# A change to a kernel

A Trainium2 kernel in Tile. Each change is traced through the code before it is run; then its result is given, and at the end why.

## The inputs

From the reference program:

~~~python
D_MODEL = 1024
BATCH = 1
SEQ = 1024
DEPTH = 1
HEAD_DIM = 64
N_Q_HEADS = 8
N_KV_HEADS = 2
GQ = N_Q_HEADS // N_KV_HEADS
WINDOW = 128
BLOCK = 128
ROPE_THETA = 10000.0
D_A = N_Q_HEADS * HEAD_DIM
D_KV = N_KV_HEADS * HEAD_DIM
CHUNK = 128
N_GROUPS = 4
D_B = D_MODEL // 2
GROUP_W = D_B // N_GROUPS
EPS = 1e-6
NEG = -1e30
SPLIT_SIZES = [D_A, D_KV, D_KV, D_A,
               D_B, D_B, D_B,
               2 * D_MODEL]
SPLIT_IDX = [int(s) for s in np.cumsum(SPLIT_SIZES)[:-1]]
D_IN = int(sum(SPLIT_SIZES))
DEPTH_2 = 2
PLE_DIM = 256
N_MIXERS = 2
GLA_HEADS = 4
GLA_KEY_DIM = D_MODEL // 2
GLA_VAL_DIM = D_MODEL
GLA_DK = GLA_KEY_DIM // GLA_HEADS
GLA_DV = GLA_VAL_DIM // GLA_HEADS
GLA_GATE_RANK = 16
GLA_GATE_NORMALIZER = 16.0
GLA_CHUNK = 64
GLA_IN = 2 * GLA_KEY_DIM + 2 * GLA_VAL_DIM + GLA_GATE_RANK
FOX_HEADS = 16
FOX_WIDTH = D_MODEL
FOX_HD = FOX_WIDTH // FOX_HEADS
FOX_BLOCK = 128
FOX_IN = 4 * FOX_WIDTH + FOX_HEADS
N_GLA = (DEPTH_2 + 1) // 2
def setup_inputs(seed=0):
    out = dict(first_inputs(seed))
    for name, value in second_inputs(seed + 1).items():
        if name != "x":
            out[name + "_2"] = value
    return out
def setup_inputs(seed=0):
    import zlib
    import numpy as np
    out = dict(_drawn_inputs(seed))
    spreads = {}
    factors = {'g_post': 2.891,
     'sinks': 8.0,
     'ln_v_g': 7.106,
     'ln_v_b': 8.0,
     'norm_mixer_2': 2.978,
     'gla_b_a_2': 2.836,
     'gla_o_norm_2': 6.101,
     'fox_q_norm_2': 8.0,
     'fox_k_norm_2': 8.0,
     'ple_norm_2': 8.0,
     'final_norm_2': 2.728}
    for name, (base, spread) in spreads.items():
        noise = np.random.default_rng([zlib.crc32(name.encode()), seed]).standard_normal(out[name].shape)
        drawn = base * np.exp(spread * noise) if base else spread * noise
        out[name] = __import__('jax').numpy.asarray(drawn.astype(out[name].dtype))
    for name, factor in factors.items():
        out[name] = (out[name] * factor).astype(out[name].dtype)
    return out
~~~

## The kernel

This version passes the check below. Parts that the changes do not touch are left out, as marked.

~~~python
from contextlib import ExitStack
import concourse.bass as bass
import concourse.tile as tile
from concourse import mybir
from concourse._compat import with_exitstack
F32 = mybir.dt.float32
F32R = mybir.dt.float32r
I32 = mybir.dt.int32
BF16 = mybir.dt.bfloat16
AF = mybir.ActivationFunctionType
ALU = mybir.AluOpType
AX = mybir.AxisListType
T = 1024
D = 1024
NT = T // 128
EPS = 1e-6
BIG = 1e30
PASSES = ((0, 0), (0, 1), (1, 0))
C_ID, C_FREQ, C_SIGN, C_KEEP = 0, 128, 129, 130
C_FOX, C_SWA, C_TRI, C_END = 130, 258, 514, 642
DBG = {}
@with_exitstack
def tile_two_block_decoder(
    ctx: ExitStack,
    tc: tile.TileContext,
    consts, x, c, positions, w_ada, b_ada, g_pre, g_post, w_in, sinks, ln_v_g, ln_v_b, w_s, b_s,
    w_proj_a, w_proj_b, w_out, p_2, norm_mixer_2, gla_w_in_2, gla_w_a2_2, gla_b_a_2,
    gla_o_norm_2, gla_w_out_2, fox_w_in_2, fox_b_f_2, fox_q_norm_2, fox_k_norm_2, fox_w_out_2,
    ple_proj_2, ple_gate_2, ple_norm_2, final_norm_2,
    out,
):
    nc = tc.nc
    V, S, G, PE, SP = nc.vector, nc.scalar, nc.gpsimd, nc.tensor, nc.sync
    x_rows = x[0]
    out_rows = out[0]
    const = ctx.enter_context(tc.tile_pool(name="const", bufs=1))
    tiny = ctx.enter_context(tc.tile_pool(name="tiny", bufs=2))
    hT_p = ctx.enter_context(tc.tile_pool(name="hT", bufs=2))
    raw_p = ctx.enter_context(tc.tile_pool(name="raw", bufs=3))
    w_p = ctx.enter_context(tc.tile_pool(name="w", bufs=2))
    dram = ctx.enter_context(tc.tile_pool(name="dram", bufs=1, space=bass.MemoryType.DRAM))
    psB = ctx.enter_context(tc.tile_pool(name="psB", bufs=4, space=bass.MemoryType.PSUM))
    def work_pools(ph, name, n4, n2, right=(), **more):
        p = ph.enter_context(tc.tile_pool(name="wk_" + name, bufs=1, reuse_waits="tile"))
        counts = dict(k4=n4, k2=n2, **more)
        pool_of = dict.fromkeys(counts, p)
        for i, (stack, tags) in enumerate(right):
            q = stack.enter_context(tc.tile_pool(name=f"wr_{name}{i}", bufs=1, side="right", reuse_waits="tile"))
            pool_of.update(dict.fromkeys(tags, q))
        def k4(name, dt=F32, shape=(128, 1024), tag="k4"):
            return pool_of[tag].tile(list(shape), dt, tag=tag, name=name, bufs=counts[tag])
        def k2(name, dt=F32, shape=(128, 512), tag="k2"):
            return pool_of[tag].tile(list(shape), dt, tag=tag, name=name, bufs=counts[tag])
        return k4, k2
    def bankB(name="bankB"):
        return psB.tile([128, 512], F32, tag="b", name=name)
    def sub3(out, in0, hi):
        V.tensor_tensor(out, in0, hi.bitcast(F32), ALU.subtract)
    def dbg(name, ap, view=None):
        if name in DBG:
            SP.dma_start(DBG[name] if view is None else view(DBG[name]), ap)
    def rstd_of(ss, n, inv_d, name):
        v = tiny.tile([128, n], F32, name="nv", tag=f"nv{n}")
        y = tiny.tile([128, n], F32, name=name, tag=f"ny{n}")
        t = tiny.tile([128, n], F32, name="nt", tag=f"nt{n}")
        V.tensor_scalar(v, ss, inv_d, EPS, ALU.mult, ALU.add)
        V.tensor_scalar(y.bitcast(I32), v.bitcast(I32), -0.5, float(0x5F3759DF), ALU.mult, ALU.add)
        for _ in range(3):
            V.scalar_tensor_tensor(t, y, 1.0, y, ALU.mult, ALU.mult)
            V.scalar_tensor_tensor(t, t, -0.5, v, ALU.mult, ALU.mult)
            V.scalar_tensor_tensor(y, t, 1.5, y, ALU.add, ALU.mult)
        return y
    def rstd_one(E, a, b):
        v, w, y, t = (tiny.tile([128, 1], F32, name=nm, tag=nm) for nm in ("ov", "ow", "oy", "ot"))
        E.tensor_scalar(v, a, b, EPS, ALU.add, ALU.add)
        E.tensor_scalar(y.bitcast(I32), v.bitcast(I32), -0.5, float(0x5F3759DF), ALU.mult, ALU.add)
        E.tensor_scalar(w, v, -0.5, None, ALU.mult)
        for _ in range(3):
            E.tensor_scalar(t, y, y, w, ALU.mult, ALU.mult)
            E.tensor_scalar(y, t, 1.5, y, ALU.add, ALU.mult)
        return y
    def split(whl_hi, whl_lo, raw):
        S.copy(whl_hi, raw)
        G.tensor_tensor(whl_lo, raw, whl_hi.bitcast(F32), ALU.subtract)
    def load_w(parts, kt=8, w=None, k_at=0):
        if w is None:
            w = w_p.tile([128, 2, 8, 256], F32R, tag="w", name="w")
        for k0 in range(0, kt, 4):
            raw = raw_p.tile([128, 4, 256], F32, tag="raw", name="raw")
            off = 0
            for src, c0, n in parts:
                SP.dma_start(
                    raw[:, :, off:off + n],
                    src[k0 * 128:(k0 + 4) * 128, c0:c0 + n].rearrange("(k p) n -> p k n", p=128),
                )
                off += n
            ks = slice(k_at + k0, k_at + k0 + 4)
            split(w[:, 0, ks, 0:off], w[:, 1, ks, 0:off], raw[:, :, 0:off])
        return w
    def load_w512(src, c0, pools):
        ws = []
        for i in range(2):
            w = pools[i].tile([128, 2, 4, 512], F32R, tag="w", name="w512")
            for j in range(2):
                k0 = 4 * i + 2 * j
                raw = raw_p.tile([128, 2, 512], F32, tag="raw", name="raw512")
# ... lines 107 to 112 left out
    def form_b_half(ps, w, mo, m, rhs, kt=8, k_at=0):
        n = 0
        for k in range(kt):
            for a, b in PASSES:
                PE.matmul(ps, lhsT=w[:, a, k_at + k, mo:mo + m], rhs=rhs(b, k),
                          start=(n == 0), stop=(n == 3 * kt - 1))
                n += 1
    def form_a_pair(ps, w, hT, tp):
        for i in range(2):
            m = 0
            for k in range(8):
                for u, v in PASSES:
                    PE.matmul(ps[:, i * 256:(i + 1) * 256], lhsT=hT_stat(hT, 2 * tp + i, u, k), rhs=w[:, v, k, :],
                              start=(m == 0), stop=(m == 23))
                    m += 1
    def store_pair(dst, tp, c0, n, src):
        SP.dma_start(dst[2 * tp * 128:(2 * tp + 2) * 128, c0:c0 + n].rearrange("(i p) c -> p i c", p=128),
                     src.rearrange("p (i c) -> p i c", i=2))
    def hT_rhs(hT, h):
        return lambda b, k: hT[h][:, b, k, :]
    def hT_stat(hT, t, a, k):
        return hT[t // 4][:, a, k, (t % 4) * 128:(t % 4) * 128 + 128]
    def new_hT(h):
        return hT_p.tile([128, 2, 8, 512], F32R, tag="hT", name=f"hT{h}")
    def transposed(hT_half, src, gain, shift=None):
        for k in range(8):
            b = bankB("tr")
            for t in range(4):
                PE.transpose(b[:, t * 128:(t + 1) * 128], src(t, k), ident)
            hi, lo = hT_half[:, 0, k, :], hT_half[:, 1, k, :]
            if shift is None:
                S.activation(hi, b, AF.Copy, scale=gain(k))
                V.scalar_tensor_tensor(lo, b, gain(k), hi.bitcast(F32), ALU.mult, ALU.subtract)
            else:
                f = k2("hfull")
                V.tensor_scalar(f, b, gain(k), shift(k), ALU.mult, ALU.add)
                S.copy(hi, f)
                G.tensor_tensor(lo, f, hi.bitcast(F32), ALU.subtract)
    def normer(k4, junk, src):
        gain = k4("gain")
        SP.dma_start(gain, src.to_broadcast([128, D]))
        sq = tiny.tile([128, NT, 2], F32, tag="nsq", name="nsq")
        res = []
        def square(t, cc, half):
            S.activation(junk, half, AF.Square, scale=1.0 / 32, accum_out=sq[:, t, cc:cc + 1])
# ... lines 158 to 175 left out
    def filler(emit, *args):
        p = tc.cur_priority
        tc.cur_priority = p + 100000
        emit(*args)
        tc.cur_priority = p
    ph1, ph_attn = ExitStack(), ExitStack()
    k4, k2 = work_pools(ph1, "1", 15, 3, [(ph_attn, ("L", "pt"))], L=5, pt=4, th=1, olo=1, trig=2)
    rows = [raw_p.tile([128, 128], F32, tag="raw", name="rows") for _ in range(2)]
    V.memset(rows[0], 0.0)
    cols = const.tile([128, 2, 32], F32, name="cols")
    R = {}
    nrow = [0, 0]
    def add_rows(z, name, src, n):
        SP.dma_start(rows[z][nrow[z]:nrow[z] + n, :], src.rearrange("(r p) -> r p", p=128))
        R[name] = (z, nrow[z])
        nrow[z] += n
    def col(name, i=0, n=1):
        z, r0 = R[name]
        return cols[:, z, r0 + i:r0 + i + n]
    def cols_of(z):
        pt_ = bankB("pc")
        PE.transpose(pt_[:, 0:128], rows[z], ident)
        V.tensor_copy(cols[:, z, :], pt_[:, 0:32])
    cst = const.tile([128, C_KEEP], F32, name="cst")
    SP.dma_start(cst, consts[:, 0:C_KEEP])
    ident = cst[:, C_ID:C_ID + 128]
    ones = const.tile([128, 128], F32, name="ones")
# ... lines 203 to 207 left out
    def other_rows():
        V.memset(rows[1], 0.0)
        add_rows(1, "b_a", gla_b_a_2[0], 4)
        add_rows(1, "o_norm", gla_o_norm_2[0], 2)
        for nm, src in (("qg", fox_q_norm_2), ("kg", fox_k_norm_2)):
            r = nrow[1]
            SP.dma_start(rows[1][r:r + 1, 0:64], src[0:1, :])
            SP.dma_start(rows[1][r:r + 1, 64:128], src[0:1, :])
            R[nm] = (1, r)
            nrow[1] += 1
        cols_of(1)
    pp_d = [dram.tile([T, D], F32, name=f"pp{i}") for i in range(2)]
    th_d = dram.tile([16, 128, T], F32, name="th_d")
    x1_d = dram.tile([T, D], F32, name="x1_d")
    with ph1 as ph:
        psA = ph.enter_context(tc.tile_pool(name="psA1", bufs=4, space=bass.MemoryType.PSUM, reuse_waits="tile"))
        def bankA(name="bankA"):
            return psA.tile([128, 512], F32, tag="a", name=name)
        def ple_load(i):
            w = w_p.tile([128, 2, 2, 1024], F32R, tag="w", name="wpl")
            ps = []
            for h in range(2):
                pt = k4("pt", F32, (128, 4, 256))
                SP.dma_start(pt, p_2[i, 0, h * 512:(h + 1) * 512, :].rearrange("(t p) n -> p t n", p=128))
                ps.append(pt)
                raw = raw_p.tile([128, 1024], F32, tag="raw", name="rawp")
                SP.dma_start(raw, ple_proj_2[i, h * 128:(h + 1) * 128, :])
                split(w[:, 0, h, :], w[:, 1, h, :], raw)
            return w, ps
        def ple_proj(w, ps, out):
            pT = {}
            for h in range(2):
                for k in range(2):
                    b = bankB("ptr")
                    for t in range(4):
                        PE.transpose(b[:, t * 128:(t + 1) * 128], ps[h][:, t, k * 128:(k + 1) * 128], ident)
# ... lines 244 to 247 left out
            for t in range(NT):
                for n in range(2):
                    a = bankA("pp")
                    m = 0
                    for k in range(2):
# ... lines 253 to 259 left out
        c_act = const.tile([128, 8], F32, name="c_act")
# ... lines 261 to 267 left out
        scsh = const.tile([128, 2, 8], F32, name="scsh")
        accs = [k4("acc") for _ in range(2)]
        for k in range(8):
            for j in range(2):
                if j:
                    w = k4("wada", tag="trig")
                else:
                    w = raw_p.tile([128, 1024], F32, tag="raw", name="wada")
# ... lines 276 to 282 left out
        def staged(i, t):
            if i == 0:
                return stage[:, t, :]
            return more[t] if t < 5 else stage[:, t - 5, :]
        def pp_stage(i):
            def out(t, n, a):
                S.copy(staged(i, t)[:, n * 512:(n + 1) * 512], a)
                if n == 1 and i == 0 and t < 3:
                    SP.dma_start(pp_d[i][t * 128:(t + 1) * 128, :], staged(i, t))
            return out
# ... lines 293 to 298 left out
        for h in range(2):
            ss = tiny.tile([128, 4], F32, tag="ss4", name="ss4")
# ... lines 301 to 337 left out
        S.activation(sin, ang, AF.Sin, scale=cst[:, C_SIGN:C_SIGN + 1])
# ... lines 339 to 342 left out
        sink_b = const.tile([128, 8], F32, name="sink_b")
        SP.dma_start(sink_b, sinks.to_broadcast([128, 8]))
        nsink = const.tile([128, 8], F32, name="nsink")
# ... lines 346 to 349 left out
        def rotated(r):
            q = k4("rot")
            for a, b in ((0, 32), (32, 0), (64, 96), (96, 64)):
                SP.dma_start(q[a:a + 32, :], r[b:b + 32, :])
            V.tensor_tensor(r, r, cos, ALU.mult)
            V.tensor_tensor(q, q, sin, ALU.mult)
            V.tensor_tensor(r, r, q, ALU.add)
            return r
        def proj_b(w, mo, name):
            res = []
            for h in range(2):
                a = bankA(name)
                form_b_half(a, w, mo, 128, hT_rhs(hT, h))
                res.append(a)
            return res
# ... lines 365 to 413 left out
        def swa_probs(kv, n):
            j0 = 1 if n == 0 else 0
            nm = tiny.tile([128, 4], F32, tag="nm", name="nm")
            rs = tiny.tile([128, 4], F32, tag="rs", name="rs")
            es = tiny.tile([128, 4], F32, tag="es", name="es")
            Ls = []
            for hp in range(2):
                sc = bankB("sc")
                L = k2("L", tag="L")
# ... lines 423 to 472 left out
        SLEAD = 2
# ... lines 474 to 499 left out
        for tp in range(4):
            mv = tiny.tile([128, 2, 2], F32, tag="mv", name="mv")
            for i in range(2):
                st = tiny.tile([128, 6], F32, tag="st", name="st")
                V.bn_stats(st, vb[tp][:, i, :])
                V.bn_aggr(mv[:, i, :], st)
            vv = tiny.tile([128, 2], F32, tag="vv", name="vv")
# ... lines 507 to 559 left out
        wr_p = ph_w.enter_context(tc.tile_pool(name="wr", bufs=1, side="right", reuse_waits="tile"))
        accs = [k2("gacc", tag=tag) for tag in ("th", "olo")]
        for k in range(8):
            w = raw_p.tile([128, 1024], F32, tag="raw", name="wgate")
# ... lines 564 to 574 left out
        for zc in range(2):
            w = load_w([(w_in0, 768 + zc * 256, 256)])
            for i in range(2):
# ... lines 578 to 587 left out
                ya.append((hi, lo))
        mT = [new_hT(h) for h in range(2)]
        for mc in range(4):
            w = load_w([(w_proj_a[0], mc * 256, 256)], kt=4, w=None)
            load_w([(w_proj_b[0], mc * 256, 256)], kt=4, w=w, k_at=4)
            for j in range(4):
                i, h = (j % 2, j // 2) if mc == 3 else (j // 2, j % 2)
                m_ = 2 * mc + i
                sl = slice(h * 512, (h + 1) * 512)
                pa, pb = bankA("pa"), bankA("pb")
                form_b_half(pa, w, i * 128, 128, lambda b_, k: ya[k][b_][:, sl], kt=4)
                form_b_half(pb, w, i * 128, 128, lambda b_, k: yb[k][b_][:, sl], kt=4, k_at=4)
# ... lines 600 to 604 left out
                G.tensor_tensor(ta, ta, tb, ALU.add)
                S.activation(mT[h][:, 0, m_, :], ta, AF.Copy, scale=0.5)
                V.scalar_tensor_tensor(mT[h][:, 1, m_, :], ta, 0.5, mT[h][:, 0, m_, :].bitcast(F32),
                                       ALU.mult, ALU.subtract)
    def token_product(stat, wsrc, w_pools, bankA, evac):
        ws = [None, None]
        order = [(cc, t) for cc in range(2) for t in range(4)] + [(cc, t) for t in range(4, NT) for cc in range(2)]
        for cc, t in order:
            if t == 0:
                ws[cc] = load_w512(wsrc, cc * 512, w_pools[cc])
            a = bankA("tp")
            m = 0
            for k in range(8):
                for u, v in PASSES:
                    PE.matmul(a, lhsT=hT_stat(stat, t, u, k), rhs=ws[cc][k // 4][:, v, k % 4, :],
                              start=(m == 0), stop=(m == 23))
                    m += 1
            evac(cc, t, a)
    def residual_stage(name, body, w_more=None):
        with ExitStack() as ph:
            psA = ph.enter_context(tc.tile_pool(name="psA_" + name, bufs=4, space=bass.MemoryType.PSUM, reuse_waits="tile"))
            w2_p = ph.enter_context(tc.tile_pool(name="w2_" + name, bufs=1 if w_more else 2, reuse_waits="tile"))
            k4, k2 = work_pools(ph, name, 8 + bool(w_more), 5, [(ph, ("x",))], x=4)
            def bankA(name="bankA"):
                return psA.tile([128, 512], F32, tag="a", name=name)
            body([[w_p, w_more], [w_p, w2_p]] if w_more else [[w_p, w_p], [w2_p, w2_p]], k4, k2, bankA)
    def x_tiles(k4):
        return [k4("x", tag="x" if t < 4 else "k4") for t in range(NT)]
    def stage_out1(wpools, k4, k2, bankA):
        nonlocal hT
        ba, gg = k4("ba"), k4("gg")
        SP.dma_start(gg, g_post.to_broadcast([128, D]))
        SP.dma_start(ba, b_ada[:, 2048:3072].to_broadcast([128, D]))
        for n in range(2):
            sl = slice(n * 512, (n + 1) * 512)
            V.tensor_tensor(ba[:, sl], ba[:, sl], gate_ps[n], ALU.add)
        V.tensor_tensor(gg, gg, ba, ALU.mult)
        ys = x_tiles(k4)
        junk = k2("junk", BF16)
        hT, square, norm = normer(k4, junk, norm_mixer_2[0:1, :])
        ysq = const.tile([128, NT, 2], F32, name="ysq")
        def evac(cc, t, a):
            y = ys[t]
            S.activation(junk, a, AF.Square, scale=1.0 / 32, accum_out=ysq[:, t, cc:cc + 1])
            if cc == 0:
                V.tensor_copy(y[:, 0:512], a)
                return
            r = rstd_one(G, ysq[:, t, 0:1], ysq[:, t, 1:2])
            for n, src in ((1, a), (0, y[:, 0:512])):
                sl = slice(n * 512, (n + 1) * 512)
                x0 = k2("x0")
                SP.dma_start(x0, x_rows[t * 128:(t + 1) * 128, sl])
                V.scalar_tensor_tensor(y[:, sl], src, r, gg[:, sl], ALU.mult, ALU.mult)
                (V, G)[n].tensor_tensor(y[:, sl], y[:, sl], x0, ALU.add)
                square(t, n, y[:, sl])
            SP.dma_start(x1_d[t * 128:(t + 1) * 128, :], y)
            dbg("x1", y, lambda o: o[t * 128:(t + 1) * 128, :])
            norm(y, t)
        token_product(mT, w_out[0], wpools, bankA, evac)
    residual_stage("o1", stage_out1, wr_p)
    ph_w.close()
    if "stop1" in DBG:
        return
    with ExitStack() as ph:
        psA = ph.enter_context(tc.tile_pool(name="psA2", bufs=4, space=bass.MemoryType.PSUM, reuse_waits="tile"))
        k4, k2 = work_pools(ph, "2", 1, 4, [(ph, ("vt", "kd", "kc")), (ph, ("k2", "sg", "at")), (ph, ("cum", "qk", "msk"))],
                            o=8, sg=3, kd=3, kc=1, at=1, cum=4, vt=2, qk=5, msk=1)
        def bankA(name="bankA"):
            return psA.tile([128, 512], F32, tag="a", name=name)
        gw = gla_w_in_2[0]
        wa = k2("wa", F32R, (128, 8, 48))
        G.memset(wa.bitcast(F32), 0.0)
# ... lines 677 to 682 left out
        SP.dma_start(a2r[32:48, :], gla_w_a2_2[0])
        a2 = [k2("a2", F32R, (48, 512), tag="sg") for _ in range(2)]
        split(*a2, a2r)
        cums = [k4("cum", tag="cum") for _ in range(4)]
        reset = k4("reset", tag="o")
        G.memset(reset, 1.0)
        G.memset(reset.rearrange("p (n c) -> p n c", c=128)[:, :, 0:1], 0.0)
        gla_mask = k2("gla_mask", I32, (128, 128), tag="msk")
        gmf = k2("gmf", F32, (128, 128))
        SP.dma_start(gmf, consts[:, C_TRI:C_TRI + 128])
        V.tensor_copy(gla_mask, gmf)
        for h in range(2):
            sl = slice(h * 512, (h + 1) * 512)
            a = bankA("alr")
            m = 0
            for k in range(8):
                for b in range(2):
                    PE.matmul(a[0:48, :], lhsT=wa[:, k, :], rhs=hT[h][:, b, k, :], start=(m == 0), stop=(m == 15))
                    m += 1
            al = k2("alh", F32R, (48, 512), tag="kd"), k2("all", F32R, (48, 512), tag="kd")
            S.copy(al[0], a[0:48, :])
            sub3(al[1], a[0:48, :], al[0])
            for hd in range(4):
                b = bankB("la")
                for m, (u, v) in enumerate(PASSES):
                    PE.matmul(b, lhsT=a2[u][:, hd * 128:(hd + 1) * 128], rhs=al[v], start=(m == 0), stop=(m == 2))
                t = k2("ab")
                S.activation(t, b, AF.Abs, bias=col("b_a", hd))
                S.activation(t, t, AF.Exp, scale=-1.0)
                S.activation(t, t, AF.Ln, bias=1.0)
                mn = k2("mn")
                V.tensor_scalar(mn, b, col("b_a", hd), 0.0, ALU.add, ALU.min)
                V.tensor_tensor(mn, mn, t, ALU.subtract)
                V.tensor_tensor_scan(cums[hd][:, sl], reset[:, sl], mn, 0.0, ALU.mult, ALU.add)
        o_tok = [k4("o_tok", tag="o") for _ in range(NT)]
        o_ss = tiny.tile([128, 4, NT], F32, tag="o_ss", name="o_ss", bufs=1)
        IG = 1.0 / 16.0
        st = k4("state", F32, (128, 4, 256))
        val, qkk, gate, decs, w_of = {}, {}, {}, {}, {}
        def emit_v(hd, halves=(0, 1)):
            if 0 in halves:
                w_of["v"] = load_w([(gw, 1024 + hd * 256, 256)])
            w = w_of["v"]
            for h in halves:
                vt = k4("vt", F32, (128, 4, 256), tag="vt")
                for i in range(2):
                    a = bankA("gv")
                    form_a_pair(a, w, hT, 2 * h + i)
                    S.copy(vt[:, 2 * i:2 * i + 2, :].rearrange("p i c -> p (i c)"), a)
                val[hd, h] = vt
        def emit_qk_gla(hd, halves=(0, 1)):
            cum = cums[hd]
            if 0 in halves:
                w_of["qk"] = load_w([(gw, hd * 128, 128), (gw, 512 + hd * 128, 128)])
                decs[hd] = tiny.tile([128, 8], F32, tag="dec", name="dec")
            w, dec = w_of["qk"], decs[hd]
            for h in halves:
                n0, n1 = 4 * h, 4 + 3 * h
                mid, end = cum[:, 63::128], cum[:, 127::128]
                V.tensor_tensor(dec[:, n0:n1], end[:, n0:n1], mid[:, n0:n1], ALU.subtract)
                V.tensor_tensor(dec[:, n0:n1], dec[:, n0:n1], mid[:, n0 + 1:n1 + 1], ALU.add)
                sl = slice(h * 512, (h + 1) * 512)
                c3 = cum[:, sl].rearrange("p (n c) -> p n c", c=128)
                cm, e3 = k2("cm"), k2("e3")
                cm3 = cm.rearrange("p (n c) -> p n c", c=128)
                G.tensor_tensor(cm3, c3, c3[:, :, 63:64].to_broadcast([128, 4, 128]), ALU.subtract)
                nt = 4 - h
                d3 = dec.rearrange("p (n o) -> p n o", o=1)[:, 4 * h:4 * h + nt, :].to_broadcast([128, nt, 128])
                G.tensor_tensor(e3.rearrange("p (n c) -> p n c", c=128)[:, 0:nt, :], d3, cm3[:, 0:nt, :], ALU.subtract)
                q_in, k_in, kdT = (k2(nm, tag=tg) for nm, tg in (("q_in", "qk"), ("k_in", "qk"), ("kdT", "kd")))
                e1 = k2("e1")
                S.activation(e1, cm, AF.Exp, scale=IG)
                a = bankA("gq")
                form_b_half(a, w, 0, 128, hT_rhs(hT, h))
                V.scalar_tensor_tensor(q_in, a, 128.0 ** -0.5, e1, ALU.mult, ALU.mult)
                S.activation(cm, cm, AF.Exp, scale=-IG)
                S.activation(e3[:, 0:nt * 128], e3[:, 0:nt * 128], AF.Exp, scale=IG)
                a = bankA("gk")
                form_b_half(a, w, 128, 128, hT_rhs(hT, h))
                V.tensor_tensor(k_in, a, cm, ALU.mult)
                V.tensor_tensor(kdT[:, 0:nt * 128], a[:, 0:nt * 128], e3[:, 0:nt * 128], ALU.mult)
                qkk[hd, h] = q_in, k_in, kdT
                S.activation(dec[:, n0:n1], dec[:, n0:n1], AF.Exp, scale=IG)
        def emit_g(hd):
            w = load_w([(gw, 2048 + hd * 256, 256)])
            for tp in range(4):
                a = bankA("gg")
                form_a_pair(a, w, hT, tp)
                t = k2("gth", tag="sg")
                S.activation(t, a, AF.Tanh, scale=0.5)
                V.scalar_tensor_tensor(t, t, 1.0, a, ALU.add, ALU.mult)
                gate[hd, tp] = t
# ... lines 775 to 822 left out
                V.scalar_tensor_tensor(sl, sl, r[:, t:t + 1], gate[hd, n // 2][:, n % 2 * 256:(n % 2 + 1) * 256],
                                       ALU.mult, ALU.mult)
        for h in range(2):
            emit_v(0, (h,))
            emit_qk_gla(0, (h,))
        emit_g(0)
        for hd in range(4):
            if hd < 3:
                for emit in (emit_v, emit_qk_gla, emit_g):
                    filler(emit, hd + 1)
            for h in range(2):
                emit_state(hd, h)
        ogain = const.tile([128, 2], F32, name="ogain")
        V.tensor_scalar(ogain, col("o_norm", 0, 2), 0.5, None, ALU.mult)
        oT = []
        for h in range(2):
            t_ = new_hT(h)
            transposed(t_, lambda q, k: o_tok[4 * h + q][:, k * 128:(k + 1) * 128], lambda k: ogain[:, k % 2:k % 2 + 1])
            oT.append(t_)
    def stage_add(x_d, wsrc, stat, i, last):
        def body(wpools, k4, k2, bankA):
            xs = x_tiles(k4)
            for t in range(NT):
                SP.dma_start(xs[t], x_d[t * 128:(t + 1) * 128, :])
            junk = k2("junk", BF16)
            hP, square, norm = normer(k4, junk, ple_norm_2[i:i + 1, :])
            done = last(k4, junk, xs)
            def evac(cc, t, a):
                sl = slice(cc * 512, (cc + 1) * 512)
                V.tensor_tensor(xs[t][:, sl], xs[t][:, sl], a, ALU.add)
                square(t, cc, xs[t][:, sl])
                if cc == 1:
                    dbg(("x2", "x4")[i], xs[t], lambda o: o[t * 128:(t + 1) * 128, :])
                    norm(xs[t], t)
            def evac_ple(cc, t, a):
                sl = slice(cc * 512, (cc + 1) * 512)
                th = k2("pth")
                S.activation(th, a, AF.Tanh, scale=0.5)
                pv = k2("ppv")
                SP.dma_start(pv, pp_d[i][t * 128:(t + 1) * 128, sl])
                V.scalar_tensor_tensor(th, th, 1.0, pv, ALU.add, ALU.mult)
                V.scalar_tensor_tensor(xs[t][:, sl], th, 0.5, xs[t][:, sl], ALU.mult, ALU.add)
                done(cc, t)
            token_product(stat, wsrc, wpools, bankA, evac)
            token_product(hP, ple_gate_2[i], wpools, bankA, evac_ple)
        return body
    x3_d = dram.tile([T, D], F32, name="x3_d")
    def next_norm(k4, junk, xs):
        nonlocal hT
        hT, square, norm = normer(k4, junk, norm_mixer_2[1:2, :])
        def done(cc, t):
            square(t, cc, xs[t][:, cc * 512:(cc + 1) * 512])
            if cc == 1:
                SP.dma_start(x3_d[t * 128:(t + 1) * 128, :], xs[t])
                dbg("x3", xs[t], lambda o: o[t * 128:(t + 1) * 128, :])
                norm(xs[t], t)
        return done
# ... lines 880 to 882 left out
    v_d = dram.tile([T, D], F32, name="v_d")
    qn_d = dram.tile([T, D], F32, name="qn_d")
    kn_d = dram.tile([T, D], F32, name="kn_d")
    y_d = dram.tile([8, 128, T], F32, name="y_d")
    rec_d = dram.tile([16, T], F32, name="rec_d")
    o_d = dram.tile([8, 128, T], F32, name="o_d")
    g_d = dram.tile([2, 128, T], F32, name="g_d")
    c_d = dram.tile([16, T], F32, name="c_d")
    fw = fox_w_in_2[0]
    qgain = const.tile([128, 1], F32, name="qgain")
    V.tensor_scalar(qgain, col("qg"), -0.125, None, ALU.mult)
    with ExitStack() as ph:
        psA = ph.enter_context(tc.tile_pool(name="psA4", bufs=2, space=bass.MemoryType.PSUM, reuse_waits="tile"))
        psS = ph.enter_context(tc.tile_pool(name="psS", bufs=2, space=bass.MemoryType.PSUM, reuse_waits="tile"))
        k4, k2 = work_pools(ph, "4", 0, 2, [(ph, ("L3", "dn", "wf"))], L3=2, L2=2, L1=2, L0=2, st=14, cb=4, src=2, dn=3,
                            pt=6, ot=4, y=1, msk=1, wf=1)
        wf = k2("wf", F32R, (128, 8, 48), tag="wf")
        G.memset(wf.bitcast(F32), 0.0)
        wfr = raw_p.tile([128, 8, 16], F32, tag="raw", name="wfr")
        SP.dma_start(wfr, fw[:, 4096:4112].rearrange("(k p) n -> p k n", p=128))
        split(wf[:, :, 0:16], wf[:, :, 32:48], wfr)
        bf = const.tile([16, 1], F32, name="bf")
        SP.dma_start(bf, fox_b_f_2.rearrange("o h -> h o"))
        fx, ft_ = k4("fx", F32, (16, T), tag="L3"), k4("ft", F32, (16, T), tag="L3")
        for h in range(2):
            sl = slice(h * 512, (h + 1) * 512)
            a = psA.tile([128, 512], F32, tag="a", name="ff")
            m = 0
            for k in range(8):
                for b in range(2):
# ... lines 913 to 916 left out
            V.scalar_tensor_tensor(fx[:, sl], a[0:16, :], bf, lo_, ALU.add, ALU.add)
            S.activation(ft_[:, sl], fx[:, sl], AF.Abs)
            S.activation(ft_[:, sl], ft_[:, sl], AF.Exp, scale=-1.0)
            S.activation(ft_[:, sl], ft_[:, sl], AF.Ln, bias=1.0)
            V.scalar_tensor_tensor(fx[:, sl], fx[:, sl], 0.0, ft_[:, sl], ALU.min, ALU.subtract)
            V.tensor_tensor_scan(ft_[:, sl], ones[0:16, 0:1].to_broadcast([16, 512]), fx[:, sl],
                                 ft_[:, 511:512] if h else 0.0, ALU.mult, ALU.add)
        SP.dma_start(c_d, ft_)
        fox_mask = k2("fox_mask", F32, (128, 128), tag="msk")
        SP.dma_start(fox_mask, consts[:, C_FOX:C_FOX + 128])
        def emit_qk(gi):
            ws = {}
            for tps, dst, c0 in ([(tps, *d_) for tps in ((0, 1), (2, 3)) for d_ in ((qn_d, 0), (kn_d, 1024))] if gi == 0
                                 else [(range(4), qn_d, 0), (range(4), kn_d, 1024)]):
                if c0 not in ws:
                    ws[c0] = load_w([(fw, c0 + gi * 256, 256)])
                w = ws[c0]
                for tp in tps:
                    a = psA.tile([128, 512], F32, tag="a", name="fp")
                    form_a_pair(a, w, hT, tp)
                    raw, sq = k2("fraw", tag="dn"), k2("fsq", tag="dn")
                    S.copy(raw, a)
                    S.activation(sq, raw, AF.Square)
                    ss = tiny.tile([128, 8], F32, tag="fss", name="fss")
# ... lines 941 to 944 left out
                    store_pair(dst, tp, gi * 256, 256, raw)
            w = load_w([(fw, 2048 + gi * 256, 256)])
            for tp in range(4):
                a = psA.tile([128, 512], F32, tag="a", name="fv")
                form_a_pair(a, w, hT, tp)
                o = k2("fo", tag="dn")
                S.copy(o, a)
                store_pair(v_d, tp, gi * 256, 256, o)
        state = {}
        def prepare(pr):
            ks, qs, ql, vhl = {}, {}, {}, {}
            cols_ = slice(pr * 128, (pr + 1) * 128)
            def source(d_, h):
                s_ = k2("fsrc", F32, (128, 4, 128), tag="src")
                SP.dma_start(s_, d_[h * 512:(h + 1) * 512, cols_].rearrange("(t p) c -> p t c", p=128))
                return s_
            def bank(d_, h):
                s_ = source(d_, h)
                b = bankB("ftr")
                for t in range(4):
                    PE.transpose(b[:, t * 128:(t + 1) * 128], s_[:, t, :], ident)
                return b
            halves = [(slice(e * 64, e * 64 + 64), slice(64 - e * 64, 128 - e * 64)) for e in range(2)]
            kg = col("kg")
            for h in (1, 0):
                b = bank(kn_d, h)
                for e, (own, other) in enumerate(halves):
                    ks[e, h] = t = k2("ks", F32R, tag="st")
                    S.activation(t[own, :], b[own, :], AF.Copy, scale=kg[own])
# ... lines 974 to 988 left out
        def scores(pr, e, m):
# ... lines 990 to 992 left out
            if m == 3:
# ... lines 994 to 997 left out
                nm = tiny.tile([128, 8, 2], F32, tag="fnm", name="fnm")
                rs = tiny.tile([128, 8], F32, tag="frs", name="frs")
                st[e] = cb, nm, rs
            cb, nm, rs = st[e]
            n = 256 * (m + 1)
            Ls = [None, None]
            for a_ in (1, 0):
                qi = 2 * m + a_
                hq, dsl = qi // 4, slice(qi % 4 * 128, (qi % 4 + 1) * 128)
                G.tensor_tensor(cb[hq][:, dsl], cb[hq][:, dsl], fox_mask, ALU.add)
                L = k4("L", F32, (128, n), tag=f"L{m}")
                nv = n - 128 * (1 - a_)
                for p_, c0 in enumerate(range(0, n, 512)):
                    c1 = min(c0 + 512, nv if nv - c0 >= 256 else n)
                    sc = psS.tile([128, 512], F32, tag="s", name="fsc")
                    k_ = st["ks"][e, p_]
                    PE.matmul(sc[:, 0:c1 - c0], lhsT=st["qs"][e, hq][:, dsl], rhs=k_[:, 0:c1 - c0], start=True, stop=False)
                    PE.matmul(sc[:, 0:c1 - c0], lhsT=st["ql"][hq][own, dsl], rhs=k_[own, 0:c1 - c0], start=False, stop=True)
                    v1 = min(c1, nv)
                    V.tensor_tensor_reduce(L[:, c0:v1], sc[:, 0:v1 - c0], cb[p_][:, 0:v1 - c0], 1.0, 3e38, ALU.add, ALU.min,
                                           nm[:, qi, p_:p_ + 1])
                if n > 512:
                    V.tensor_tensor(nm[:, qi, 0:1], nm[:, qi, 0:1], nm[:, qi, 1:2], ALU.min)
                S.activation(L[:, 0:nv], L[:, 0:nv], AF.Exp, bias=nm[:, qi, 0:1], scale=-1.0, accum_out=rs[:, qi:qi + 1])
                Ls[a_] = L
            st["L", e, m] = Ls
        def values(pr, e, m):
# ... lines 1025 to 1030 left out
            if m % 2 == 1:
                st["ob"] = bankB("fo")
            ob = st["ob"]
            osl = ob[:, (m % 2) * 256:(m % 2 + 1) * 256]
            pts = {}
            for jj in range(m + 2):
                if jj <= m:
                    b = bankB("fpt")
                    last = jj == m
                    for i in range(2):
# ... lines 1041 to 1069 left out
        def finish(pr, e):
# ... lines 1071 to 1102 left out
            for h in range(2):
# ... lines 1104 to 1108 left out
                if pr == 6:
# ... lines 1110 to 1112 left out
                    SP.dma_start(y_d[6, :, sl], us[h])
                else:
                    SP.dma_start(o_d[pr, :, sl], us[h])
        def split_y(h, pr, y_):
            hi, lo = fT[h][:, 0, pr, :], fT[h][:, 1, pr, :]
            S.activation(hi, y_, AF.Copy, scale=0.5)
            V.scalar_tensor_tensor(lo, y_, 0.5, hi.bitcast(F32), ALU.mult, ALU.subtract)
        def emit_gates(gc):
            w = load_w([(fw, 3072 + gc * 256, 256)])
            for h in range(2):
                for i in range(2):
                    pr = 2 * gc + i
                    sl = slice(h * 512, (h + 1) * 512)
                    a = psA.tile([128, 512], F32, tag="a", name="fg")
                    form_b_half(a, w, i * 128, 128, hT_rhs(hT, h))
                    t = k2("fgt", tag="y")
                    S.activation(t, a, AF.Tanh, scale=0.5)
# ... lines 1130 to 1140 left out
        LEAD = 2
        fT = []
        for j in range(LEAD):
            scores(*steps[j])
        for i, (pr, e, m) in enumerate(steps):
            if (e, m) == (1, 3):
                if pr % 2 == 0 and pr < 6:
# ... lines 1148 to 1163 left out
    def final(k4, junk, xs):
        gg = k4("gain")
        SP.dma_start(gg, final_norm_2.rearrange("(o n) -> o n", o=1).to_broadcast([128, D]))
        sq = tiny.tile([128, NT, 2], F32, tag="nsq", name="nsq")
        def done(cc, t):
            S.activation(junk, xs[t][:, cc * 512:(cc + 1) * 512], AF.Square, scale=1.0 / 32,
                         accum_out=sq[:, t, cc:cc + 1])
            if cc == 0:
                return
            o = k4("xn")
            r = rstd_one(V, sq[:, t, 0:1], sq[:, t, 1:2])
            for n in range(2):
                sl = slice(n * 512, (n + 1) * 512)
                V.scalar_tensor_tensor(o[:, sl], xs[t][:, sl], r, gg[:, sl], ALU.mult, ALU.mult)
                SP.dma_start(out_rows[t * 128:(t + 1) * 128, sl], o[:, sl])
        return done
    residual_stage("o3", stage_add(x3_d, fox_w_out_2[0], fT, 1, final))
_INS = [
# ... lines 1182 to 1186 left out
_OUTS = [((1, 1024, 1024), "float32")]
def _constants():
# ... lines 1189 to 1200 left out
    a[:, C_FREQ] = np.tile(inv.astype(np.float32), 4)
    a[:, C_SIGN] = np.where(np.arange(128) % 64 < 32, -1.0, 1.0)
    return a
def kernel(**inputs):
# ... lines 1205 to 1211 left out
    for name in ["consts"] + _INS:
        a = _constants() if name == "consts" else _np.ascontiguousarray(inputs[name])
        arrays[f"in_{name}_dram"] = a
        args.append(nc.dram_tensor(f"in_{name}_dram", a.shape, _mybir.dt.from_np(a.dtype), kind="ExternalInput").ap())
    for i, (shape, dtype) in enumerate(_OUTS):
        dt = _mybir.dt.from_np(_np.dtype(dtype))
        args.append(nc.dram_tensor(f"out_{i}_dram", shape, dt, kind="ExternalOutput").ap())
# ... lines 1219 to 1224 left out
~~~

## The check

Each version is built for the chip and then run in the instruction-level simulator with its race detector on. The run must end, and the outputs must be finite and agree with the reference within bounds. A version can fail by a data race, a semaphore race, a deadlock, NaN or inf, wrong values, a read of memory that it has not written, or a refusal by the build. The simulator fills memory that was never written with NaN and refuses most reads of bytes that still belong to an earlier tile. Tile gives a tile its slot at its first write; tiles of one tag take their slots in the order in which the code first writes them, while other ready work may be reordered; a deadlock over slots is found when the kernel is built.

## Change 1, to the kernel above

~~~diff
--- before.py
+++ after.py
@@ -39,6 +39,7 @@
     raw_p = ctx.enter_context(tc.tile_pool(name="raw", bufs=3))
     w_p = ctx.enter_context(tc.tile_pool(name="w", bufs=2))
     dram = ctx.enter_context(tc.tile_pool(name="dram", bufs=1, space=bass.MemoryType.DRAM))
+    psA = ctx.enter_context(tc.tile_pool(name="psA", bufs=2, space=bass.MemoryType.PSUM, reuse_waits="tile"))
     psB = ctx.enter_context(tc.tile_pool(name="psB", bufs=4, space=bass.MemoryType.PSUM))
     def work_pools(ph, name, n4, n2, right=(), **more):
         p = ph.enter_context(tc.tile_pool(name="wk_" + name, bufs=1, reuse_waits="tile"))
@@ -52,6 +53,12 @@
         def k2(name, dt=F32, shape=(128, 512), tag="k2"):
             return pool_of[tag].tile(list(shape), dt, tag=tag, name=name, bufs=counts[tag])
         return k4, k2
+    turn = [0]
+    def bankA(name="bankA", tag=None):
+        if tag is None:
+            turn[0] ^= 1
+            tag = "as"[turn[0]]
+        return psA.tile([128, 512], F32, tag=tag, name=name)
     def bankB(name="bankB"):
         return psB.tile([128, 512], F32, tag="b", name=name)
     def sub3(out, in0, hi):
@@ -220,9 +227,6 @@
     th_d = dram.tile([16, 128, T], F32, name="th_d")
     x1_d = dram.tile([T, D], F32, name="x1_d")
     with ph1 as ph:
-        psA = ph.enter_context(tc.tile_pool(name="psA1", bufs=4, space=bass.MemoryType.PSUM, reuse_waits="tile"))
-        def bankA(name="bankA"):
-            return psA.tile([128, 512], F32, tag="a", name=name)
         def ple_load(i):
             w = w_p.tile([128, 2, 2, 1024], F32R, tag="w", name="wpl")
             ps = []
@@ -606,7 +610,7 @@
                 S.activation(mT[h][:, 0, m_, :], ta, AF.Copy, scale=0.5)
                 V.scalar_tensor_tensor(mT[h][:, 1, m_, :], ta, 0.5, mT[h][:, 0, m_, :].bitcast(F32),
                                        ALU.mult, ALU.subtract)
-    def token_product(stat, wsrc, w_pools, bankA, evac):
+    def token_product(stat, wsrc, w_pools, evac):
         ws = [None, None]
         order = [(cc, t) for cc in range(2) for t in range(4)] + [(cc, t) for t in range(4, NT) for cc in range(2)]
         for cc, t in order:
@@ -622,15 +626,12 @@
             evac(cc, t, a)
     def residual_stage(name, body, w_more=None):
         with ExitStack() as ph:
-            psA = ph.enter_context(tc.tile_pool(name="psA_" + name, bufs=4, space=bass.MemoryType.PSUM, reuse_waits="tile"))
             w2_p = ph.enter_context(tc.tile_pool(name="w2_" + name, bufs=1 if w_more else 2, reuse_waits="tile"))
             k4, k2 = work_pools(ph, name, 8 + bool(w_more), 5, [(ph, ("x",))], x=4)
-            def bankA(name="bankA"):
-                return psA.tile([128, 512], F32, tag="a", name=name)
-            body([[w_p, w_more], [w_p, w2_p]] if w_more else [[w_p, w_p], [w2_p, w2_p]], k4, k2, bankA)
+            body([[w_p, w_more], [w_p, w2_p]] if w_more else [[w_p, w_p], [w2_p, w2_p]], k4, k2)
     def x_tiles(k4):
         return [k4("x", tag="x" if t < 4 else "k4") for t in range(NT)]
-    def stage_out1(wpools, k4, k2, bankA):
+    def stage_out1(wpools, k4, k2):
         nonlocal hT
         ba, gg = k4("ba"), k4("gg")
         SP.dma_start(gg, g_post.to_broadcast([128, D]))
@@ -660,17 +661,14 @@
             SP.dma_start(x1_d[t * 128:(t + 1) * 128, :], y)
             dbg("x1", y, lambda o: o[t * 128:(t + 1) * 128, :])
             norm(y, t)
-        token_product(mT, w_out[0], wpools, bankA, evac)
+        token_product(mT, w_out[0], wpools, evac)
     residual_stage("o1", stage_out1, wr_p)
     ph_w.close()
     if "stop1" in DBG:
         return
     with ExitStack() as ph:
-        psA = ph.enter_context(tc.tile_pool(name="psA2", bufs=4, space=bass.MemoryType.PSUM, reuse_waits="tile"))
         k4, k2 = work_pools(ph, "2", 1, 4, [(ph, ("vt", "kd", "kc")), (ph, ("k2", "sg", "at")), (ph, ("cum", "qk", "msk"))],
                             o=8, sg=3, kd=3, kc=1, at=1, cum=4, vt=2, qk=5, msk=1)
-        def bankA(name="bankA"):
-            return psA.tile([128, 512], F32, tag="a", name=name)
         gw = gla_w_in_2[0]
         wa = k2("wa", F32R, (128, 8, 48))
         G.memset(wa.bitcast(F32), 0.0)
@@ -691,7 +689,7 @@
         gmf = k2("gmf", F32, (128, 128))
         SP.dma_start(gmf, consts[:, C_TRI:C_TRI + 128])
         V.tensor_copy(gla_mask, gmf)
-        for h in range(2):
+        def emit_decays(h):
             sl = slice(h * 512, (h + 1) * 512)
             a = bankA("alr")
             m = 0
@@ -702,18 +700,21 @@
             al = k2("alh", F32R, (48, 512), tag="kd"), k2("all", F32R, (48, 512), tag="kd")
             S.copy(al[0], a[0:48, :])
             sub3(al[1], a[0:48, :], al[0])
-            for hd in range(4):
-                b = bankB("la")
-                for m, (u, v) in enumerate(PASSES):
-                    PE.matmul(b, lhsT=a2[u][:, hd * 128:(hd + 1) * 128], rhs=al[v], start=(m == 0), stop=(m == 2))
-                t = k2("ab")
-                S.activation(t, b, AF.Abs, bias=col("b_a", hd))
+            for hp in range(2):
+                t, mn = k4("ab", tag="o"), k4("mn", tag="o")
+                for i in range(2):
+                    hd = 2 * hp + i
+                    b = bankA("la")
+                    for m, (u, v) in enumerate(PASSES):
+                        PE.matmul(b, lhsT=a2[u][:, hd * 128:(hd + 1) * 128], rhs=al[v], start=(m == 0), stop=(m == 2))
+                    S.activation(t[:, i * 512:(i + 1) * 512], b, AF.Abs, bias=col("b_a", hd))
+                    V.tensor_scalar(mn[:, i * 512:(i + 1) * 512], b, col("b_a", hd), 0.0, ALU.add, ALU.min)
                 S.activation(t, t, AF.Exp, scale=-1.0)
                 S.activation(t, t, AF.Ln, bias=1.0)
-                mn = k2("mn")
-                V.tensor_scalar(mn, b, col("b_a", hd), 0.0, ALU.add, ALU.min)
                 V.tensor_tensor(mn, mn, t, ALU.subtract)
-                V.tensor_tensor_scan(cums[hd][:, sl], reset[:, sl], mn, 0.0, ALU.mult, ALU.add)
+                for i in range(2):
+                    V.tensor_tensor_scan(cums[2 * hp + i][:, sl], reset[:, sl], mn[:, i * 512:(i + 1) * 512], 0.0,
+                                         ALU.mult, ALU.add)
         o_tok = [k4("o_tok", tag="o") for _ in range(NT)]
         o_ss = tiny.tile([128, 4, NT], F32, tag="o_ss", name="o_ss", bufs=1)
         IG = 1.0 / 16.0
@@ -823,8 +824,9 @@
                 V.scalar_tensor_tensor(sl, sl, r[:, t:t + 1], gate[hd, n // 2][:, n % 2 * 256:(n % 2 + 1) * 256],
                                        ALU.mult, ALU.mult)
         for h in range(2):
+            emit_decays(h)
             emit_v(0, (h,))
-            emit_qk_gla(0, (h,))
+        emit_qk_gla(0)
         emit_g(0)
         for hd in range(4):
             if hd < 3:
@@ -840,7 +842,7 @@
             transposed(t_, lambda q, k: o_tok[4 * h + q][:, k * 128:(k + 1) * 128], lambda k: ogain[:, k % 2:k % 2 + 1])
             oT.append(t_)
     def stage_add(x_d, wsrc, stat, i, last):
-        def body(wpools, k4, k2, bankA):
+        def body(wpools, k4, k2):
             xs = x_tiles(k4)
             for t in range(NT):
                 SP.dma_start(xs[t], x_d[t * 128:(t + 1) * 128, :])
@@ -863,8 +865,8 @@
                 V.scalar_tensor_tensor(th, th, 1.0, pv, ALU.add, ALU.mult)
                 V.scalar_tensor_tensor(xs[t][:, sl], th, 0.5, xs[t][:, sl], ALU.mult, ALU.add)
                 done(cc, t)
-            token_product(stat, wsrc, wpools, bankA, evac)
-            token_product(hP, ple_gate_2[i], wpools, bankA, evac_ple)
+            token_product(stat, wsrc, wpools, evac)
+            token_product(hP, ple_gate_2[i], wpools, evac_ple)
         return body
     x3_d = dram.tile([T, D], F32, name="x3_d")
     def next_norm(k4, junk, xs):
@@ -892,8 +894,6 @@
     qgain = const.tile([128, 1], F32, name="qgain")
     V.tensor_scalar(qgain, col("qg"), -0.125, None, ALU.mult)
     with ExitStack() as ph:
-        psA = ph.enter_context(tc.tile_pool(name="psA4", bufs=2, space=bass.MemoryType.PSUM, reuse_waits="tile"))
-        psS = ph.enter_context(tc.tile_pool(name="psS", bufs=2, space=bass.MemoryType.PSUM, reuse_waits="tile"))
         k4, k2 = work_pools(ph, "4", 0, 2, [(ph, ("L3", "dn", "wf"))], L3=2, L2=2, L1=2, L0=2, st=14, cb=4, src=2, dn=3,
                             pt=6, ot=4, y=1, msk=1, wf=1)
         wf = k2("wf", F32R, (128, 8, 48), tag="wf")
@@ -906,7 +906,7 @@
         fx, ft_ = k4("fx", F32, (16, T), tag="L3"), k4("ft", F32, (16, T), tag="L3")
         for h in range(2):
             sl = slice(h * 512, (h + 1) * 512)
-            a = psA.tile([128, 512], F32, tag="a", name="ff")
+            a = bankA(tag="a", name="ff")
             m = 0
             for k in range(8):
                 for b in range(2):
@@ -932,7 +932,7 @@
                     ws[c0] = load_w([(fw, c0 + gi * 256, 256)])
                 w = ws[c0]
                 for tp in tps:
-                    a = psA.tile([128, 512], F32, tag="a", name="fp")
+                    a = bankA(tag="a", name="fp")
                     form_a_pair(a, w, hT, tp)
                     raw, sq = k2("fraw", tag="dn"), k2("fsq", tag="dn")
                     S.copy(raw, a)
@@ -945,7 +945,7 @@
                     store_pair(dst, tp, gi * 256, 256, raw)
             w = load_w([(fw, 2048 + gi * 256, 256)])
             for tp in range(4):
-                a = psA.tile([128, 512], F32, tag="a", name="fv")
+                a = bankA(tag="a", name="fv")
                 form_a_pair(a, w, hT, tp)
                 o = k2("fo", tag="dn")
                 S.copy(o, a)
@@ -1009,7 +1009,7 @@
                 nv = n - 128 * (1 - a_)
                 for p_, c0 in enumerate(range(0, n, 512)):
                     c1 = min(c0 + 512, nv if nv - c0 >= 256 else n)
-                    sc = psS.tile([128, 512], F32, tag="s", name="fsc")
+                    sc = bankA(tag="s", name="fsc")
                     k_ = st["ks"][e, p_]
                     PE.matmul(sc[:, 0:c1 - c0], lhsT=st["qs"][e, hq][:, dsl], rhs=k_[:, 0:c1 - c0], start=True, stop=False)
                     PE.matmul(sc[:, 0:c1 - c0], lhsT=st["ql"][hq][own, dsl], rhs=k_[own, 0:c1 - c0], start=False, stop=True)
@@ -1123,7 +1123,7 @@
                 for i in range(2):
                     pr = 2 * gc + i
                     sl = slice(h * 512, (h + 1) * 512)
-                    a = psA.tile([128, 512], F32, tag="a", name="fg")
+                    a = bankA(tag="a", name="fg")
                     form_b_half(a, w, i * 128, 128, hT_rhs(hT, h))
                     t = k2("fgt", tag="y")
                     S.activation(t, a, AF.Tanh, scale=0.5)
~~~

### Trace

1. Hunks in order.
 - A pool `psA` with `bufs=2` opens beside `psB`. One `bankA(name, tag=None)` toggles `turn[0]` and picks tag "a" or "s".
 - The pools `psA1`, `psA_<name>`, `psA2`, `psA4` and `psS` go, with their local `bankA` functions.
 - `token_product`, `stage_out1` and `body` lose the `bankA` parameter.
 - The decay loop becomes `emit_decays(h)`. Bank `la` moves from `psB` to `psA`, and `ab`/`mn` move from tag `k2` (512 wide) to tag `o` (1024 wide, two heads each).
 - The start sequence is now decays and `emit_v` per half, then `emit_qk_gla(0)` over both halves.
 - Phase 4 calls `bankA(tag="a")` and `bankA(tag="s")`.

2. PSUM space. Each tile is [128, 512] fp32, or 2048 bytes, one bank. `psA` holds tags "a" and "s" at 2 each, so 4 banks, and `psB` holds 4. The sum is 8, and the Trainium skill (PSUM page) gives 8 banks per partition. Before, each phase also had 4 + 4, with phase 4 at 2 + 2 + 4. The space closes exactly.

3. Names. Does any printed caller still pass or use a removed name? `token_product(mT, w_out[0], wpools, evac)` matches `(stat, wsrc, w_pools, evac)`. The two calls in `stage_add` match too. `residual_stage` calls `body(..., k4, k2)`, and both `stage_out1` and `body` take three arguments. Inside `token_product`, `bankA("tp")` resolves to the enclosing function's single definition. `psA` is now bound once, so the closure cannot see a rebinding. Printed uses of `psS` are all replaced. Parts of `scores`, `values`, `finish` and `emit_gates` are left out, so nothing is concluded about those lines.

4. Alternation in place of a four-deep tag. Can splitting one FIFO of 4 into two FIFOs of 2 block? `proj_b` takes two successive tiles, one of each tag. `pa, pb` likewise take one each. `token_product` takes one tile at a time and evacuates it. A trip of `token_product`: tile 0 on "s", 1 on "a", 2 on "s", 3 on "a"; tile 4 needs tile 0 released by `evac`, which depends on no later bank. Where printed code holds banks, it consumes them in the order they were taken. A block would need tiles i and i+2 both held while i+4 is required for their release, and no printed line does that. `gate_ps` is made in left-out lines. It is read after `ph1` closed the old `psA1`.

5. Phase 2 fillers. `filler(emit_v, 1)` precedes `emit_state(0, h)` in code. With `vt=2` both slots are held by `val[0, 0]` and `val[0, 1]`, so four `gv` banks fill and wait for `emit_state`. If `emit_state` took `psA` banks, would it now wait behind them? In the passing code those four `gv` tiles already filled all four slots of tag "a" in code order, so an `emit_state` using that pool could not have been built. The split keeps the same four banks and the same order. The body of `emit_state` is left out; this bounds it without guessing its lines.

6. Slots of tag `o`, count 8. First writes in code order: `reset` (1); `emit_decays(0)` writes t, mn, t, mn (2 to 5); `emit_decays(1)` writes t, mn, t (6 to 8), then mn (9). Request 9 needs a free slot while `reset` is still held for the final scan, which itself reads that mn. Would request 9 be tied to `reset`'s slot? Slots come from a free pool, not a fixed rotation. The passing `final` shows it: `xs[4..7]` and the gains stay live in `k4` while eight `xn` tiles pass through what remains, which a rotation could not do. Request 9 therefore takes the slot of `emit_decays(0)`'s first t or mn. Those are released after `V.tensor_tensor(mn, mn, t, ...)` and the two scans of half 0, and neither waits on half 1.

7. `o_tok` against the temporaries. The `k4("o_tok", tag="o")` calls come before `emit_decays` runs, which looks like an inversion: eight `o_tok` holding all slots before `ab` gets one. A slot is given at the first write, and `o_tok` is a result of `emit_state`, emitted after both decay calls and `emit_g(0)`. So the order is `reset`, eight temporaries, eight `o_tok`. By then the nine earlier tiles end at the last scan, which needs no `o_tok`.

8. Decay arithmetic. hp=0 covers hd 0 and 1; hp=1 covers 2 and 3. `t[:, i * 512:(i + 1) * 512]` is written by Abs for i=0 and 1 before `S.activation(t, t, AF.Exp, ...)` reads all 1024 columns, so no unwritten bytes are read. `mn` is filled likewise before the subtraction. The scan writes `cums[2 * hp + i][:, sl]` from `mn[:, i * 512:(i + 1) * 512]`, with `reset` zero at every 128th column, so initial 0.0 is right in both halves. The operands are legal: ScalarE and VectorE may read PSUM, the outputs are fp32 in SBUF, and each VectorE op has at most one PSUM tensor input. ACT and DVE both read bank `la`. The skill's PSUM page warns that even two reads of one bank collide, and Tile serializes same-bank pairs of two engines within a tensor.

9. Half ordering. For h=0, `emit_qk_gla` reads `mid[:, n0 + 1:n1 + 1]`, that is mid 1 to 4, and mid 4 is column 575, in half 1 of `cum`. If the halves were still interleaved, this would read `cums` before the half 1 scan. The new loop ends with `emit_decays(1)` and `emit_v(0, (1,))`, and only then comes `emit_qk_gla(0)`. For h=1, mid 5 to 7 and `end` 4 to 6 are also written.

10. Other tags.
 - `kd=3`: alh, all of half 0, alh of half 1, then all of half 1 reuses a half 0 slot after its `la` matmuls; `kdT` twice follows.
 - `sg=3`: `a2` keeps two until `emit_decays(1)`, before any `gth`.
 - `k2=4`: `wa` stays until the half 1 `alr` matmuls, which do not depend on `cm`, `e3` or `e1`.
 - `qk=5`: four are taken for head 0.
 - `w` has 2 slots: v, then qk; `emit_g` waits for v, which ends with `emit_v(0, (1,))`.
 None of these loops back on itself.

11. Python scope. `emit_decays` assigns its own `m`, `t`, `b`, `a`, `al` and `sl`, and reads `hT`, `wa`, `a2`, `reset` and `cums`, all bound before its first call; `hT` is rebound only later by `next_norm`.

12. Phase 4. Tag "a" serves `ff`, `fp`, `fv` and `fg`, and tag "s" serves `fsc`, two banks each as in `psA4` and `psS`. The explicit tag leaves `turn` alone. Score tiles and filler projections therefore stay in separate queues.

13. Weighing. No printed line leads to a failure. The riskiest new access is the ninth `o` tile, needed while `reset` is live; it is closed by the scans of half 0 that free its slot, and the cross-half `mid` read is closed by placing `emit_qk_gla(0)` after the loop. The residual risk is a left-out `bankA` use that holds two banks of one tag. The forecast is that the version passes.

Verdict before the run: it passes the check (chance of passing: 85 in 100).

### Result

The version passed the check.

## Why change 1 passed

A near version read memory that it had not written, or went out of bounds:

~~~text
RuntimeError: Attempt to read data for sbuf tensor cum_6164 (id: 647) accessed memory that's potentially conflicting with
  - xn_5890 (line 52, id: 615)
~~~

From that version to this one:

~~~diff
--- before.py
+++ after.py
@@ -827,5 +827,5 @@
             emit_decays(h)
             emit_v(0, (h,))
-            emit_qk_gla(0, (h,))
+        emit_qk_gla(0)
         emit_g(0)
         for hd in range(4):
~~~

The easiest place to break is the half-0 part of `emit_qk_gla`, which looks one chunk ahead. With `n0, n1 = 0, 4`, the line `V.tensor_tensor(dec[:, n0:n1], dec[:, n0:n1], mid[:, n0 + 1:n1 + 1], ALU.add)` reads entries 1 to 4 of `mid = cum[:, 63::128]`. Entry 4 is column 63 + 4·128 = 575, which lies in half 1. Only the scan in `emit_decays(1)` writes it, through `cums[2 * hp + i][:, sl]` with `sl` 512 to 1024.

In the kernel before the change, `for h in range(2):` finished all scans of both halves before any `emit_qk_gla`. The change moves the scans into `emit_decays(h)`, called inside the start loop. The line `emit_qk_gla(0)`, placed after that loop, restores the order: both halves of `cums[0]` are written before the first look-ahead.

The near version called `emit_qk_gla(0, (h,))` inside the loop, so half 0 read column 575 before `emit_decays(1)` existed in program order. Tile orders a read after writes already issued; it cannot wait for a later one. The message fits: `cum_6164` was read where the bytes still belonged to `xn_5890`. It names no instruction, but in `emit_qk_gla(0, (0,))` the `mid` read is the only one that reaches half 1 of `cum`, and the moved call is the only line that differs. The rule, a write before every read, comes from the check and the message.

The trace in hindsight. The forecast was right. Step 9 decided it: `mid` 1 to 4 for half 0, `mid` 4 at column 575, and the call moved behind the loop. The recount agrees, and the near version's failure is the one that step describes. Step 13 ranked the ninth `o` tile above this read; the near run shows that the read was what broke. Step 7 rests on the left-out `emit_state` for the first write of `o_tok`; step 5 reasons around the same body, and step 6 infers the slot rule from `final`. The pass settles, for this build, that the `o` slots and the split bank tags do not deadlock; no run on the chip is shown.

To carry over. When a loop that fills a whole tile is split by halves and interleaved with its reader, work out the reader's last column by hand, look-ahead indices included, and check that the half holding it is written earlier in program order.
